# A change to a kernel

A Trainium2 kernel in raw Bass. Each change is traced through the code before it is run; then its result is given, and at the end why.

## The inputs

From the reference program:

~~~python
D_MODEL = 1024
BATCH = 1
SEQ = 1024
DEPTH = 1
CHUNK = 64
N_META = 16
N_SB_HEADS = 8
SB_HEAD_DIM = 64
SB_WIDTH = N_SB_HEADS * SB_HEAD_DIM
CONV_CHANNELS = 512
CONV_KERNEL = 31
MIX_WIDTH = SB_WIDTH + CONV_CHANNELS
IN_COLS = 3 * SB_WIDTH + 2 * CONV_CHANNELS
D_FF = ((8 * D_MODEL // 3 + 255) // 256) * 256
QUERY_BLOCK = 128
EPS = 1e-6
kernel_name = "hybrid_stickbreak_conformer_conv_block"
_drawn_inputs = setup_inputs
def setup_inputs(seed: int = 0) -> dict:
    key = jax.random.key(seed)
    ks = jax.random.split(key, 16)
    f32 = jnp.float32
    nrm = lambda k, shape, s: jax.random.normal(k, shape, f32) * s
    return {
        "x": jax.random.normal(ks[0], (BATCH, SEQ, D_MODEL), f32),
        "meta_tokens": nrm(ks[1], (N_META, D_MODEL), 1.0),
        "mix_norm_g": 1.0 + nrm(ks[2], (DEPTH, D_MODEL), 0.02),
        "w_in": nrm(ks[3], (DEPTH, D_MODEL, IN_COLS), D_MODEL ** -0.5),
        "conv_dw_w": nrm(ks[4], (DEPTH, CONV_KERNEL, CONV_CHANNELS), CONV_KERNEL ** -0.5),
        "conv_dw_b": nrm(ks[5], (DEPTH, CONV_CHANNELS), 0.02),
        "conv_ln_g": 1.0 + nrm(ks[6], (DEPTH, CONV_CHANNELS), 0.02),
        "conv_ln_b": nrm(ks[7], (DEPTH, CONV_CHANNELS), 0.02),
        "w_out": nrm(ks[8], (DEPTH, MIX_WIDTH, D_MODEL), MIX_WIDTH ** -0.5),
        "ffn_norm_g": 1.0 + nrm(ks[9], (DEPTH, D_MODEL), 0.02),
        "w_gate": nrm(ks[10], (DEPTH, D_MODEL, D_FF), D_MODEL ** -0.5),
        "w_up": nrm(ks[11], (DEPTH, D_MODEL, D_FF), D_MODEL ** -0.5),
        "w_down": nrm(ks[12], (DEPTH, D_FF, D_MODEL), D_FF ** -0.5),
        "final_norm_g": 1.0 + nrm(ks[13], (D_MODEL,), 0.02),
    }
def setup_inputs(seed=0):
    import zlib
    import numpy as np
    out = dict(_drawn_inputs(seed))
    spreads = {}
    factors = {'mix_norm_g': 4.137,
     'conv_dw_b': 3.813,
     'conv_ln_g': 15.863,
     'conv_ln_b': 36.056,
     'ffn_norm_g': 4.37,
     'final_norm_g': 20.543}
    for name, (base, spread) in spreads.items():
        noise = np.random.default_rng([zlib.crc32(name.encode()), seed]).standard_normal(out[name].shape)
        drawn = base * np.exp(spread * noise) if base else spread * noise
        out[name] = __import__('jax').numpy.asarray(drawn.astype(out[name].dtype))
    for name, factor in factors.items():
        out[name] = (out[name] * factor).astype(out[name].dtype)
    return out
~~~

## The kernel

This version passes the check below. Parts that the changes do not touch are left out, as marked.

~~~python
import math
from contextlib import ExitStack
import concourse.bass as bass
from concourse import mybir
F32 = mybir.dt.float32
F32R = mybir.dt.float32r
BF16 = mybir.dt.bfloat16
ALU = mybir.AluOpType
ACT = mybir.ActivationFunctionType
P = 128
BANK = 512
PASSES = ((0, 0), (0, 1), (1, 0))
def hybrid_block(nc, x, meta_tokens, mix_norm_g, w_in, conv_dw_w, conv_dw_b, conv_ln_g, conv_ln_b,
                 w_out, ffn_norm_g, w_gate, w_up, w_down, final_norm_g, out, v_dram):
    D = x.shape[2]
    L = x.shape[1]
    META = meta_tokens.shape[0]
    T = META + L
    KD = D // P
    TILES = L // P
    CONV_K, CH = conv_dw_w.shape[1], conv_dw_w.shape[2]
    FF = w_gate.shape[2]
    CHUNKS = FF // P // 2
    SB = w_out.shape[1] - CH
    DH = 64
    PAIRS = SB // (2 * DH)
    KB = T // P + 1
    PAD = CONV_K - 1 - META
# ... lines 29 to 40 left out
    UNITS = [(h, i) for h in range(2) for i in range(TILES)]
# ... lines 42 to 53 left out
        for _, i in UNITS:
            c.append(c[-1] + len(f(i)))
        return c
    CZ, CT = counted(z_chunks), counted(t_banks)
    NZ, NT, NU, NG = CZ[-1], CT[-1], len(UNITS), len(UNITS) // 4
    assert NZ % 2 == 0 and NT % 4 == 0
    GROUPS = ([("k", g) for g in range(3)] + [("q", g) for g in range(2)]
              + [("cg", g) for g in range(3)] + [("ca", g) for g in range(3)])
    FIRST = 5
    DVE_G = {("k", g): g for g in range(3)} | {("q", g): 3 + g for g in range(2)} | {("ca", g): 5 + g for g in range(3)}
    NP = CONV_K + 3
    ctx = ExitStack()
    with ctx:
        def sem(name):
            return ctx.enter_context(nc.semaphore(name))
        def region(name, size, *stages):
            found = []
            for tensors in stages:
                with ExitStack() as stack:
                    for n, shape, dt in tensors:
                        found.append(stack.enter_context(nc.sbuf_tensor(n, shape, dt)))
            ctx.enter_context(nc.sbuf_tensor(name, [P, size], F32))
            return found
        (hn_hi, hn_lo, wo_hi, wo_lo, gu1_hi, gu1_lo, wd_hi, wd_lo, wd_raw, act_hi, act_lo, sil, prod) = region(
            "region1", 2 * KD * T,
            [("hn_hi", [P, KD, T], F32R), ("hn_lo", [P, KD, T], F32R)],
            [("wo_hi", [P, KD, D], F32R), ("wo_lo", [P, KD, D], F32R)],
            [("gu1_hi", [P, 2, KD, P], F32R), ("gu1_lo", [P, 2, KD, P], F32R),
             ("wd_hi", [P, 2, D], F32R), ("wd_lo", [P, 2, D], F32R), ("wd_raw", [P, 2, D], F32),
# ... lines 83 to 91 left out
        (wv_hi, wv_lo, mix) = region(
            "region3", KD * L,
            [("wv_hi", [P, KD, SB], F32R), ("wv_lo", [P, KD, SB], F32R)],
            [("mix", [P, TILES, KD, P], F32)])
        (wp_hi, wp_lo, ms_hi, ms_lo, xn2, g2b, ost, gfb) = region(
            "region4", 4 * KD * P,
            [("wp_hi", [P, 2, KD, P], F32R), ("wp_lo", [P, 2, KD, P], F32R)],
            [("ms_hi", [P, 2, 4, P], F32R), ("ms_lo", [P, 2, 4, P], F32R), ("xn2", [P, D], F32),
             ("g2b", [P, D], F32)],
            [("ost", [P, 2, D], F32), ("gfb", [P, D], F32)])
        (par_nat, u_pad, u_next, acc, gu0_hi, gu0_lo) = region(
            "region5", PAD + 2 * T + 2 * L,
            [("par_nat", [NP, CH], F32)],
            [("u_pad", [P, PAD + T], F32), ("u_next", [P, T], F32), ("acc", [P, 2, L], F32)],
            [("gu0_hi", [P, 2, KD, P], F32R), ("gu0_lo", [P, 2, KD, P], F32R)])
        def keep(name, shape, dt):
            return ctx.enter_context(nc.sbuf_tensor(name, shape, dt))
# ... lines 109 to 114 left out
        par = keep("par", [P, 4, NP], F32)
        parp = keep("parp", [P, NP], F32)
        half = keep("half", [P, 1], F32)
        sumsq = keep("sumsq", [P, 3 * (TILES + 1)], F32)
        var = keep("var", [P, 3 * (TILES + 1)], F32)
        rstd = keep("rstd", [P, 3 * (TILES + 1)], F32)
# ... lines 121 to 131 left out
        xt_ready, xhi_ready, xlo_ready = sem("xt_ready"), sem("xhi_ready"), sem("xlo_ready")
# ... lines 133 to 136 left out
        pj_ready, pj_free_dve, pj_free_act = sem("pj_ready"), sem("pj_free_dve"), sem("pj_free_act")
        pj_hi = sem("pj_hi")
        k_dup, v_loaded, v_zeroed = sem("k_dup"), sem("v_loaded"), sem("v_zeroed")
        u_zeroed, u_ready, conv_step = sem("u_zeroed"), sem("u_ready"), sem("conv_step")
        z_ready, z_free, scanned, w_ready = sem("z_ready"), sem("z_free"), sem("scanned"), sem("w_ready")
        tail_zeroed, t_ready, t_copied, pv_used, pv_evac = sem("tail_zeroed"), sem("t_ready"), sem("t_copied"), sem("pv_used"), sem("pv_evac")
        ln_t, ln_stat, ln_agg, ln_var_s, ln_rstd_s, ln_norm = sem("ln_t"), sem("ln_stat"), sem("ln_agg"), sem("ln_var_s"), sem("ln_rstd_s"), sem("ln_norm")
        ln_back, ln_silu, ms_hi_s, ms_lo_s, ms_used = sem("ln_back"), sem("ln_silu"), sem("ms_hi_s"), sem("ms_lo_s"), sem("ms_used")
        wo_ready, h_ready = sem("wo_ready"), sem("h_ready")
        xres_loaded = [sem("xres_loaded0"), sem("xres_loaded1")]
        h_sumsq, h_var, h_rstd, hn_ready = sem("h_sumsq"), sem("h_var"), sem("h_rstd"), sem("hn_ready")
        ht_ready, hhi_ready, hlo_ready = sem("ht_ready"), sem("hhi_ready"), sem("hlo_ready")
        wd_loaded, dhi_done, dlo_done = sem("wd_loaded"), sem("dhi_done"), sem("dlo_done")
        g_ready, u_ready2, silu_done, prod_done = sem("g_ready"), sem("u_ready2"), sem("silu_done"), sem("prod_done")
# ... lines 151 to 156 stand in the diff
        CH_WO = CH_LOOP + 4 * (PAIRS - 1)
        CH_GU = CH_WO + KD
        def pj_bank(kind, g):
            return PJ + GROUPS.index((kind, g)) % 2
        def pj_count(kind, g, p):
            return 6 + 11 * p + GROUPS.index((kind, g)) + 1
        def used_up(kind, p):
            return pj_ready, pj_count(kind, 1 if kind == "q" else 2, p)
# ... lines 165 to 173 left out
        def _(sp):
# ... lines 175 to 208 left out
            sp.wait_ge(v_stored[0], 16 * 5)
            sp.wait_ge(v_stored[1], 16 * 4)
            sp.wait_ge(v_zeroed, 1)
            def pair_loads(p, more):
                if more:
                    load_tile(CH_LOOP + 4 * p, 0, w_in_t, CG0 + P * (p + 1))
                    load_tile(CH_LOOP + 4 * p + 1, 1, w_in_t, CA0 + P * (p + 1))
# ... lines 216 to 222 stand in the diff
                sp.dma_start(vs[0:T - FB * P, FB, :], v_dram[FB * P:T, bass.ds(P * p, P)]).then_inc(v_loaded, 16)
                sp.wait_ge(pj_free_dve, 3 + 8 * p + 3)
                sp.dma_start(kd[DH:2 * DH, :, :, :].bitcast(F32), kd[0:DH, :, :, :].bitcast(F32)).then_inc(k_dup, 16)
                if more:
# ... lines 227 to 237 left out
            for i in range(TILES):
                sp.wait_ge(ms_lo_s, 2 * i + 2)
                sp.dma_start(mix[:, i, :, :].rearrange("p k t -> p (k t)"),
                             x[0, i * P:(i + 1) * P, :]).then_inc(xres_loaded[i % 2], 16)
            sp.wait_ge(wo_ready, 2 * TILES)
            sp.wait_ge(ht_ready, TILES)
            sp.dma_start(gfb[:, :], final_norm_g.partition_broadcast(P)).then_inc(gf_loaded, 16)
            def ffn_loads(c, more):
# ... lines 246 to 252 stand in the diff
                    load_tile(CH_GU + 2 * f + 5, 1, w_up_t, P * (f + 2))
            with sp.Fori(0, CHUNKS - 1) as c:
                ffn_loads(c, True)
            ffn_loads(CHUNKS - 1, False)
            for i in range(TILES):
                sp.wait_ge(o_ready, i + 1)
                sp.dma_start(out[0, i * P:(i + 1) * P, :], ost[:, i % 2, :]).then_inc(o_stored[i % 2], 16)
            for s in o_stored:
# ... lines 261 to 266 stand in the diff
            pool.memset(half[:, :], -0.5).then_inc(consts, 1)
            pool.memset(ones[:, :], 1.0).then_inc(consts, 1)
            pool.memset(zeros[:, :], 0.0).then_inc(consts, 1)
            pool.wait_ge(consts, 6)
            pool.affine_select(out=ident[:, :], in_=ident[:, :], compare_op=ALU.not_equal, fill=1.0,
                               base=0, pattern=[[-1, P]], channel_multiplier=1).then_inc(consts, 1)
            pool.affine_select(out=ident_bf[:, :], in_=ident_bf[:, :], compare_op=ALU.not_equal, fill=1.0,
                               base=0, pattern=[[-1, P]], channel_multiplier=1).then_inc(consts, 1)
            pool.affine_select(out=mask_bf[:, :], in_=mask_bf[:, :], compare_op=ALU.is_ge, fill=0.0,
                               base=0, pattern=[[1, P]], channel_multiplier=-1).then_inc(consts, 1)
            def root(src, v, dst, scale, ready, n, v_sem, r_sem):
                pool.wait_ge(ready, n)
                pool.tensor_scalar(v, src, scale, EPS, ALU.mult, ALU.add).then_inc(v_sem, 1)
                pool.wait_ge(v_sem, n)
                rows = src.shape[0]
                pool.tensor_tensor(dst, v, half[0:rows, :], ALU.pow).then_inc(r_sem, 1)
# ... lines 283 to 285 left out
            def lo(j, slot, dst, hi):
                pool.wait_ge(whi_done, j + 1)
                pool.tensor_tensor(dst, raw[:, slot, :], hi.bitcast(F32), ALU.subtract).then_inc(wlo_done, 1)
            def wp(t, slot):
                return t[:, slot, :, :].rearrange("p k c -> p (k c)")
# ... lines 291 to 293 left out
            x_root(1)
            for t in range(2, TILES + 1):
                if t < 6:
                    lo(t - 2, t % 2, wv(wv_lo, t - 2), wv(wv_hi, t - 2))
                x_root(t)
            for j in (CH_CG0, CH_CA0, CH_K0, CH_Q0):
                lo(j, j % 2, wp(wp_lo, j % 2), wp(wp_hi, j % 2))
            pool.wait_ge(par_ready, 1)
            pool.memset(u_pad[:, 0:PAD], 0.0).then_inc(u_zeroed, 1)
            pool.wait_ge(xlo_ready, TILES + 1)
            pool.wait_ge(v_stored[0], 16 * 5)
            pool.wait_ge(v_stored[1], 16 * 4)
            pool.memset(vs[:, KB - 1, :], 0.0).then_inc(v_zeroed, 1)
            def pair(p, more):
                if more:
# ... lines 309 to 316 stand in the diff
                        for m in (2, 3):
                            lo(CH_LOOP + 4 * p + m, m % 2, wp(wp_lo, m % 2), wp(wp_hi, m % 2))
# ... lines 319 to 326 stand in the diff
                pool.wait_ge(ln_agg, i + 1)
# ... lines 328 to 339 stand in the diff
                    lo(CH_GU + 2 * f + 2 + n, n, wp(gu1_lo, n), wp(gu1_hi, n))
                if more:
                    for n in range(2):
                        lo(CH_GU + 2 * f + 4 + n, n, wp(gu0_lo, n), wp(gu0_hi, n))
                pool.wait_ge(dhi_done, c + 1)
                pool.tensor_tensor(wd_lo[:, :, :], wd_raw[:, :, :], wd_hi[:, :, :].bitcast(F32), ALU.subtract).then_inc(dlo_done, 1)
# ... lines 346 to 352 left out
        def _(act):
            def hi(j, slot, dst, wait=None):
                if wait:
                    act.wait_ge(*wait)
                act.wait_ge(raw_loaded[slot], 8 * (j - slot) + 16)
                act.activation(dst, raw[:, slot, :], ACT.Copy).then_inc(whi_done, 1)
            def wp(slot):
                return wp_hi[:, slot, :, :].rearrange("p k c -> p (k c)")
# ... lines 361 to 374 left out
            def copy_v(b):
                act.wait_ge(v_ready, b + 1)
                if b >= 2:
                    act.wait_ge(v_stored[b % 2], 16 * (b // 2))
                act.activation(v_stage[:, b % 2, :], ps[:, PV + b % 2, :], ACT.Copy).then_inc(v_copied, 1)
                act.wait_ge(v_copied, b + 1)
                if b < T // P:
                    act.dma_start(v_dram[b * P:(b + 1) * P, :], v_stage[:, b % 2, :]).then_inc(v_stored[b % 2], 16)
# ... lines 383 to 388 stand in the diff
                if t < 4:
                    j = t
                    hi(j, j % 2, wv_hi[:, 2 * j:2 * j + 2, :].rearrange("p k c -> p (k c)"))
# ... lines 392 to 394 left out
                if t == 7:
                    hi(CH_CG0, 0, wp(0))
                if t == 8:
# ... lines 398 to 411 stand in the diff
            act.wait_ge(v_stored[1], 16 * 4)
            act.wait_ge(xlo_ready, TILES + 1)
            def split_hi(kind, g, p):
# ... lines 415 to 483 stand in the diff
                act.wait_ge(ln_back, i + 1)
                for c in range(4):
                    act.activation(mix[:, i, 4 + c, :], ps[:, Z + 1, c * P:(c + 1) * P], ACT.Silu,
                                   bias=par[:, c, CONV_K + 2:CONV_K + 3],
                                   scale=par[:, c, CONV_K + 1:CONV_K + 2]).then_inc(ln_silu, 1)
            def mix_hi(i, part):
                if i and part == 0:
                    act.wait_ge(ms_used, i)
                if i and part == 1:
                    act.wait_ge(wo_ready, 2 * i)
                if part:
                    act.wait_ge(ln_silu, 4 * (i + 1))
                act.activation(ms_hi[:, part, :, :], mix[:, i, 4 * part:4 * part + 4, :], ACT.Copy).then_inc(ms_hi_s, 1)
            def square_h(i):
                act.wait_ge(h_ready, 2 * (i + 1))
                if i:
                    act.wait_ge(ht_ready, i)
                act.activation(xn2[:, :], mix[:, i, :, :].rearrange("p k t -> p (k t)"), ACT.Square,
                               accum_out=sumsq[:, TILES + 1 + i:TILES + 2 + i]).then_inc(h_sumsq, 1)
            def evac_h(i):
# ... lines 504 to 522 stand in the diff
                hi(j, n, dst[:, n, :, :].rearrange("p k c -> p (k c)"), wait)
            def silu(f):
                for tg in range(2):
                    act.wait_ge(g_ready, 2 * f + tg + 1)
                    act.wait_ge(prod_done, 2 * f)
                    act.activation(sil[:, tg * BANK:(tg + 1) * BANK], ps[:, PJ + tg, :], ACT.Silu).then_inc(silu_done, 1)
# ... lines 529 to 549 left out
            for i in range(TILES):
                act.wait_ge(d_added, 16 * (CHUNKS - 1) + 2 * (i + 1))
                if i == 0:
                    act.wait_ge(hlo_ready, TILES)
                if i >= 2:
                    act.wait_ge(o_stored[i % 2], 16 * (i // 2))
                act.activation(ost[:, i % 2, :], mix[:, i, :, :].rearrange("p k t -> p (k t)"), ACT.Square,
# ... lines 557 to 562 stand in the diff
            def norm_x(t):
                r = META if t == 0 else P
# ... lines 565 to 567 left out
                dve.scalar_tensor_tensor(out=xnorm[0:r, t % 2, :], in0=xin[0:r, t % 2, :], scalar=rstd[0:r, t:t + 1],
                                         in1=g1b[0:r, :], op0=ALU.mult, op1=ALU.mult).then_inc(xn_ready, 1)
# ... lines 570 to 586 left out
                dve.tensor_tensor(u_next[:, c0:c0 + n], ps[:, pj_bank("ca", g), 0:n], u_next[:, c0:c0 + n],
                                  ALU.mult).then_inc(pj_free_dve, 1)
            def split_lo(kind, g, p):
                c0, n = tok(kind, g)
                order = DVE_G[kind, g]
                for h in range(2):
                    dve.wait_ge(pj_hi, 10 * p + 2 * order + h + 1)
                    src = ps[DH * h:DH * h + DH, pj_bank(kind, g), 0:n]
                    if kind == "k":
                        dst, high = kd[0:DH, h, 1, c0:c0 + n], kd[0:DH, h, 0, c0:c0 + n]
                    else:
# ... lines 598 to 647 stand in the diff
                pair(p, True)
            pair(PAIRS - 1, False)
# ... lines 650 to 659 left out
            def mix_lo(i, part):
                dve.wait_ge(ms_hi_s, 2 * i + part + 1)
                dve.tensor_tensor(ms_lo[:, part, :, :], mix[:, i, 4 * part:4 * part + 4, :],
                                  ms_hi[:, part, :, :].bitcast(F32), ALU.subtract).then_inc(ms_lo_s, 1)
            def residual(i):
                dve.wait_ge(xres_loaded[i % 2], 16 * (i // 2 + 1))
                hrow = mix[:, i, :, :].rearrange("p k t -> p (k t)")
                for dh in range(2):
                    dve.wait_ge(wo_ready, 2 * i + dh + 1)
                    c = slice(dh * BANK, (dh + 1) * BANK)
                    dve.tensor_tensor(hrow[:, c], ps[:, (PJ, PV)[i % 2] + dh, :], hrow[:, c], ALU.add).then_inc(h_ready, 1)
            def norm_h(i):
# ... lines 672 to 675 left out
                dve.scalar_tensor_tensor(out=xn2[:, :], in0=mix[:, i, :, :].rearrange("p k t -> p (k t)"),
                                         scalar=rstd[:, n:n + 1], in1=g2b[:, :], op0=ALU.mult, op1=ALU.mult).then_inc(hn_ready, 1)
            def lo_h(i):
                dve.wait_ge(hhi_ready, i + 1)
                dve.tensor_tensor(hn2_lo[:, :, i * P:(i + 1) * P],
                                  ps[:, TB:TB + 2, :].rearrange("p b (k t) -> p (b k) t", k=4),
                                  hn2_hi[:, :, i * P:(i + 1) * P].bitcast(F32), ALU.subtract).then_inc(hlo_ready, 1)
# ... lines 683 to 701 stand in the diff
                for tg in range(2):
                    c = slice(tg * BANK, (tg + 1) * BANK)
                    dve.wait_ge(silu_done, 2 * f + tg + 1)
                    dve.wait_ge(u_ready2, 2 * f + tg + 1)
                    dve.wait_ge(act_lo_s, f)
                    dve.tensor_tensor(prod[:, c], sil[:, c], ps[:, Z + tg, :], ALU.mult).then_inc(prod_done, 1)
# ... lines 708 to 739 left out
            for i in range(TILES):
                for dh in range(2):
# ... lines 742 to 746 left out
                    dve.tensor_tensor(hrow, ps[:, TB + n % 4, :], hrow, ALU.add).then_inc(d_added, 1)
                if i:
                    norm_out(i - 1)
# ... lines 750 to 755 stand in the diff
                last = pe.transpose(ps[:, PJ, c * NP:(c + 1) * NP], par_nat[:, c * P:(c + 1) * P], ident[0:NP, 0:NP])
# ... lines 757 to 767 left out
            def project_v(b):
                c0 = min(b * P, T - P)
                if b == 0:
                    pe.wait_ge(wlo_done, 4)
                pe.wait_ge(xlo_ready, min(b + 2, TILES + 1))
                if b >= 2:
                    pe.wait_ge(v_copied, b - 1)
                hn, wv = (hn_hi, hn_lo), (wv_hi, wv_lo)
                for k in range(KD):
                    for s, m in PASSES:
                        last = pe.matmul(ps[:, PV + b % 2, :], hn[s][:, k, c0:c0 + P], wv[m][:, k, :],
                                         start=(k == 0 and s == m == 0), stop=(k == KD - 1 and s == 1))
# ... lines 780 to 789 stand in the diff
                    waits = []
                    if g == 0:
# ... lines 792 to 795 left out
                        waits.append((wlo_done, n + 1))
                    if idx >= 2:
                        before = GROUPS[idx - 2]
                        if loop or idx - 2 >= FIRST:
                            waits.append(freed(*before, p))
                    else:
                        waits.append(freed(*GROUPS[9 + (idx + 1) % 2], p - 1))
                    if not loop and idx == FIRST:
                        waits.append((par_ready, 1))
                    slot = 0 if kind in ("k", "cg") else 1
                    c0, n = tok(kind, g)
                    for w in waits:
                        pe.wait_ge(*w)
                    w_, hn = (wp_hi, wp_lo), (hn_hi, hn_lo)
                    for k in range(KD):
                        for s, m in PASSES:
                            last = pe.matmul(ps[:, pj_bank(kind, g), 0:n], w_[s][:, slot, k, :], hn[m][:, k, c0:c0 + n],
# ... lines 813 to 829 stand in the diff
                                             stop=(part == 1 and c0 + used <= d0))
                        lo, hi = max(d0, c0), c0 + used
                        if hi > lo:
                            last = pe.matmul(ps[:, Z + m % 2, lo - c0:hi - c0], ident_bf[:, :],
                                             mask_bf[:, lo - d0:hi - d0], start=False, stop=True)
                        last.then_inc(z_ready, 1)
                def transpose_w(n, banks):
                    h, i = UNITS[n]
                    for b in banks:
                        m = CT[n] + b
                        if b == 0:
# ... lines 841 to 847 stand in the diff
                        last.then_inc(t_ready, 1)
                def attend(n):
# ... lines 850 to 868 stand in the diff
                    if n < NU:
# ... lines 870 to 875 left out
            with pe.Fori(0, PAIRS - 1) as p:
                pair(p, True)
# ... lines 878 to 884 stand in the diff
                    last = pe.transpose(ps[:, Z, c * P:(c + 1) * P], mix[:, i, 4 + c, :], ident[:, :])
# ... lines 886 to 892 left out
            def w_out_part(i, part):
                if i == 0 and part == 0:
                    pe.wait_ge(wlo_done, CH_WO + KD)
                if i >= 2 and part == 0:
                    pe.wait_ge(h_ready, 2 * (i - 1))
                pe.wait_ge(ms_lo_s, 2 * i + part + 1)
                ms, wo = (ms_hi, ms_lo), (wo_hi, wo_lo)
                for dh in range(2):
                    for k in range(4):
                        for s, m in PASSES:
                            last = pe.matmul(ps[:, (PJ, PV)[i % 2] + dh, :], ms[s][:, part, k, :],
                                             wo[m][:, 4 * part + k, dh * BANK:(dh + 1) * BANK],
                                             start=(part == 0 and k == 0 and s == m == 0),
                                             stop=(part == 1 and k == 3 and s == 1))
                    if part:
                        last.then_inc(wo_ready, 1)
                if not part:
                    last.then_inc(ms_used, 1)
            def transpose_h(i):
                pe.wait_ge(hn_ready, i + 1)
                pe.wait_ge(hlo_ready, i)
                for k in range(KD):
                    last = pe.transpose(ps[:, TB + k // 4, (k % 4) * P:(k % 4 + 1) * P],
# ... lines 916 to 936 stand in the diff
                        for k in range(KD):
                            for s, m in PASSES:
                                last = pe.matmul(ps[:, bank, :], w_[s][:, n, k, :],
                                                 hn2[m][:, k, tg * BANK:(tg + 1) * BANK],
                                                 start=(k == 0 and s == m == 0), stop=(k == KD - 1 and s == 1))
# ... lines 942 to 948 stand in the diff
                        n = 2 * i + dh
                        if not (first and n < 4):
                            pe.wait_ge(d_added, 16 * c + n - 3)
                        for t in range(2):
                            for s, m in PASSES:
                                last = pe.matmul(ps[:, TB + n % 4, :], a[s][:, t, i * P:(i + 1) * P],
# ... lines 955 to 963 stand in the diff
            gate_up(3, 1)
            with pe.Fori(2, CHUNKS) as c:
                gate_up(2 * c, 0)
# ... lines 967 to 971 left out
def kernel(**inputs):
# ... lines 973 to 977 left out
    for name in _INS:
        a = np.ascontiguousarray(inputs[name])
        arrays[f"in_{name}"] = a
        args.append(nc.dram_tensor(f"in_{name}", a.shape, mybir.dt.from_np(a.dtype), kind="ExternalInput").ap())
# ... lines 982 to 989 left out
~~~

## The check

Each version is built for the chip and then run in the instruction-level simulator with its race detector on. The run must end, and the outputs must be finite and agree with the reference within bounds. A version can fail by a data race, a semaphore race, a deadlock, NaN or inf, wrong values, a read of memory that it has not written, or a refusal by the build. The simulator fills memory that was never written with NaN and refuses most reads of bytes that still belong to an earlier tile. The race detector takes semaphore waits and drains, with what follows from them, as order. Queue order serves between TensorE's matmuls and transposes, except in the row-tile case below; on another engine it does not order a compute instruction's write after an earlier compute instruction's read, whatever the distance. It also counts as data races, when nothing orders them, two engines on one PSUM bank and 32-partition quadrant, reads included; two matmuls from different row tiles of one tiling mode into one bank and quadrant; and two Pool instructions in which different Q7 cores both read or both write the same 16 partitions, the cores being counted from each operand's start partition. A wait on an engine's compute instruction covers its earlier compute instructions. Most reads of SBUF or PSUM bytes last written under another tensor's name are refused, padding included.

## Change 1, to the kernel above

~~~diff
--- before.py
+++ after.py
@@ -151,6 +151,10 @@
         act_hi_s, act_lo_s, d_ready, d_added = sem("act_hi_s"), sem("act_lo_s"), sem("d_ready"), sem("d_added")
         o_sumsq, o_var, o_rstd, o_ready = sem("o_sumsq"), sem("o_var"), sem("o_rstd"), sem("o_ready")
         o_stored = [sem("o_stored0"), sem("o_stored1")]
+        def past(n):
+            return n + 1
+        HELD_BACK = 2
+        EARLY = 15
         block = ctx.enter_context(nc.Block())
         CH_V, CH_CG0, CH_CA0, CH_K0, CH_Q0 = 0, 4, 5, 6, 7
         CH_LOOP = 8
@@ -216,7 +220,7 @@
                 else:
                     for k in range(2):
                         load_chunk(CH_WO + k, raw[:, k, :], w_out_t[:, k, :], k)
-                sp.wait_ge(pv_used, NT * p)
+                sp.wait_ge(pv_used, past(NT * p))
                 FB = T // P
                 sp.dma_start(vs[:, 0:FB, :], v_dram[0:FB * P, bass.ds(P * p, P)].rearrange(
                     "(b p) c -> p b c", p=P)).then_inc(v_loaded, 16)
@@ -246,7 +250,7 @@
                 f = 2 * c
                 load_tile(CH_GU + 2 * f + 2, 0, w_gate_t, P * (f + 1))
                 load_tile(CH_GU + 2 * f + 3, 1, w_up_t, P * (f + 1))
-                sp.wait_ge(dlo_done, c)
+                sp.wait_ge(dlo_done, past(c))
                 sp.dma_start(wd_raw[:, :, :], w_down_t[:, bass.ds(f, 2), :]).then_inc(wd_loaded, 16)
                 if more:
                     load_tile(CH_GU + 2 * f + 4, 0, w_gate_t, P * (f + 2))
@@ -261,6 +265,7 @@
                 sp.wait_ge(s, 16 * TILES // 2)
         @block.gpsimd
         def _(pool):
+            pool.sem_inc(dlo_done, 1)
             pool.memset(ident[:, :], 0.0).then_inc(consts, 1)
             pool.memset(ident_bf[:, :], 0.0).then_inc(consts, 1)
             pool.memset(mask_bf[:, :], -1e30).then_inc(consts, 1)
@@ -309,8 +314,11 @@
                     for n in range(2):
                         lo(CH_LOOP + 4 * p + n, n, wp(wp_lo, n), wp(wp_hi, n))
                 for n, (h, i) in enumerate(UNITS):
+                    if not more and n in (3, 11):
+                        for k in range(0, 6) if n == 3 else range(6, KD):
+                            lo(CH_WO + k, k % 2, wo_lo[:, k, :], wo_hi[:, k, :])
                     if i < 3:
-                        pool.wait_ge(t_ready, NT * p + (CT[n - 2] if n >= 3 else 0))
+                        pool.wait_ge(t_ready, past(NT * p + (CT[n - 2] if n >= 3 else 0)))
                         zero = zeros[:, :].broadcast_to([P, KB * P - width(i)])
                         pool.tensor_tensor(wbeta[:, n % 3, width(i):KB * P], zero, zero, ALU.mult).then_inc(tail_zeroed, 1)
                     if i == 2 and h == 0 and more:
@@ -319,8 +327,6 @@
             with pool.Fori(0, PAIRS - 1) as p:
                 pair(p, True)
             pair(PAIRS - 1, False)
-            for k in range(KD):
-                lo(CH_WO + k, k % 2, wo_lo[:, k, :], wo_hi[:, k, :])
             for n in range(2):
                 lo(CH_GU + n, n, wp(gu0_lo, n), wp(gu0_hi, n))
             for i in range(TILES):
@@ -328,12 +334,13 @@
                 pool.tensor_scalar(ln_var[:, i:i + 1], bn2[:, 2 * i + 1:2 * i + 2], 1.0, EPS, ALU.mult, ALU.add).then_inc(ln_var_s, 1)
                 pool.wait_ge(ln_var_s, i + 1)
                 pool.tensor_tensor(ln_rstd[:, i:i + 1], ln_var[:, i:i + 1], half[:, :], ALU.pow).then_inc(ln_rstd_s, 1)
-                if i >= 1:
-                    h_root = TILES + i
+                if i >= 2:
+                    h_root = TILES + i - 1
                     root(sumsq[:, h_root:h_root + 1], var[:, h_root:h_root + 1], rstd[:, h_root:h_root + 1],
-                         1.0 / D, h_sumsq, i, h_var, h_rstd)
-            n = 2 * TILES
-            root(sumsq[:, n:n + 1], var[:, n:n + 1], rstd[:, n:n + 1], 1.0 / D, h_sumsq, TILES, h_var, h_rstd)
+                         1.0 / D, h_sumsq, i - 1, h_var, h_rstd)
+            for i in range(TILES - 1, TILES + 1):
+                n = TILES + i
+                root(sumsq[:, n:n + 1], var[:, n:n + 1], rstd[:, n:n + 1], 1.0 / D, h_sumsq, i, h_var, h_rstd)
             def ffn(c, more):
                 f = 2 * c
                 for n in range(2):
@@ -383,6 +390,8 @@
                 else:
                     n = T - b * P
                     act.dma_start(v_dram[b * P:T, :], v_stage[P - n:P, b % 2, :]).then_inc(v_stored[b % 2], 16)
+            for s in (z_free, t_copied, pv_evac):
+                act.sem_inc(s, 1)
             square_x(0)
             square_x(1)
             for t in range(TILES + 1):
@@ -398,14 +407,21 @@
                     hi(CH_CA0, 1, wp(1))
                 if t >= 3:
                     copy_v(t - 3)
-            for b in range(TILES - 2, TILES + 1):
-                copy_v(b)
             def sigmoid_gate(p):
                 for g, (c0, n) in enumerate(ALL_TOKENS):
                     act.wait_ge(pj_ready, pj_count("cg", g, p))
                     act.activation(u_next[:, c0:c0 + n], ps[:, pj_bank("cg", g), 0:n], ACT.Sigmoid).then_inc(pj_free_act, 1)
+            def conv_input(p):
+                act.wait_ge(conv_step, past((CONV_K + 1) * p))
+                act.wait_ge(pj_free_dve, 3 + 8 * p)
+                act.activation(parp[:, :], par[:, bass.ds(p, 1), :].rearrange("p a c -> p (a c)"), ACT.Copy).then_inc(u_ready, 1)
+                act.activation(u_pad[:, PAD:PAD + T], u_next[:, :], ACT.Copy).then_inc(u_ready, 1)
             act.wait_ge(par_ready, 1)
             sigmoid_gate(-1)
+            act.wait_ge(u_zeroed, 1)
+            conv_input(0)
+            for b in range(TILES - 2, TILES + 1):
+                copy_v(b)
             hi(CH_K0, 0, wp(0), used_up("cg", -1))
             hi(CH_Q0, 1, wp(1), used_up("ca", -1))
             act.wait_ge(v_stored[0], 16 * 5)
@@ -415,69 +431,66 @@
                 c0, n = tok(kind, g)
                 act.wait_ge(pj_ready, pj_count(kind, g, p))
                 if g == 0:
-                    act.wait_ge(z_ready, NZ * p)
+                    act.wait_ge(z_ready, past(NZ * p))
                 for h in range(2):
                     dst = kd[0:DH, h, 0, c0:c0 + n] if kind == "k" else qst[0:DH, h, g * BANK:(g + 1) * BANK]
                     act.activation(dst, ps[DH * h:DH * h + DH, pj_bank(kind, g), 0:n], ACT.Copy).then_inc(pj_hi, 1)
             def pair(p, more):
-                act.wait_ge(conv_step, (CONV_K + 1) * p)
-                act.wait_ge(pj_free_dve, 3 + 8 * p)
-                act.wait_ge(u_zeroed, 1)
-                act.activation(parp[:, :], par[:, bass.ds(p, 1), :].rearrange("p a c -> p (a c)"), ACT.Copy).then_inc(u_ready, 1)
-                act.activation(u_pad[:, PAD:PAD + T], u_next[:, :], ACT.Copy).then_inc(u_ready, 1)
                 for g in range(3):
                     split_hi("k", g, p)
                 if more:
                     hi(CH_LOOP + 4 * p, 0, wp(0), used_up("k", p))
-                for g in range(2):
-                    split_hi("q", g, p)
+                split_hi("q", 0, p)
                 if more:
+                    split_hi("q", 1, p)
                     hi(CH_LOOP + 4 * p + 1, 1, wp(1), used_up("q", p))
                     act.wait_ge(u_ready, 2 * p + 2)
                     sigmoid_gate(p)
                     hi(CH_LOOP + 4 * p + 2, 0, wp(0), used_up("cg", p))
                 def sigmoids(n):
                     h, i = UNITS[n]
-                    act.wait_ge(t_ready, NT * p + (CT[n - 2] if n >= 3 else 0))
+                    act.wait_ge(t_ready, past(NT * p + (CT[n - 2] if n >= 3 else 0)))
                     chunks = z_chunks(i)
                     for c, (c0, _, used) in enumerate(chunks):
                         m = CZ[n] + c
-                        act.wait_ge(z_ready, NZ * p + m + 1)
+                        act.wait_ge(z_ready, past(NZ * p + m + 1))
                         zp = ps[:, Z + m % 2, 0:used]
                         act.activation(gq[:, n % 3, c0:c0 + used], zp, ACT.Sigmoid, scale=-SCALE)
                         act.activation(wbeta[:, n % 3, c0:c0 + used], zp, ACT.Sigmoid, scale=SCALE).then_inc(z_free, 1)
                 def copy_t(n):
                     for b, blocks in enumerate(t_banks(UNITS[n][1])):
                         m = CT[n] + b
-                        act.wait_ge(t_ready, NT * p + m + 1)
-                        act.wait_ge(pv_used, NT * p + max(m - 3, 0))
+                        act.wait_ge(t_ready, past(NT * p + m + 1))
+                        act.wait_ge(pv_used, past(NT * p + max(m - 3, 0)))
                         c = len(blocks) * P
                         act.activation(w_t[:, m % 4, 0:len(blocks), :].rearrange("p b t -> p (b t)"),
                                        ps[:, TB + m % 2, 0:c], ACT.Copy).then_inc(t_copied, 1)
                 def evac_attention(g):
                     h = g // 2
-                    act.wait_ge(pv_used, NT * p + CT[4 * g + 4])
+                    act.wait_ge(pv_used, past(NT * p + CT[4 * g + 4]))
                     act.activation(mix[DH * h:DH * h + DH, 4 * (g % 2):4 * (g % 2) + 4, bass.ds(p, 1), :].rearrange("p i a t -> p i (a t)"),
                                    ps[DH * h:DH * h + DH, PV + g % 2, :].rearrange("p (i t) -> p i t", i=4),
                                    ACT.Copy).then_inc(pv_evac, 1)
                 sigmoids(0)
                 sigmoids(1)
-                if more:
-                    hi(CH_LOOP + 4 * p + 3, 1, wp(1), used_up("ca", p))
+                if not more:
+                    split_hi("q", 1, p)
                 for n in range(NU):
                     if n + 2 < NU:
                         sigmoids(n + 2)
                     copy_t(n)
+                    if n == 0 and more:
+                        conv_input(p + 1)
+                        hi(CH_LOOP + 4 * p + 3, 1, wp(1), used_up("ca", p))
                     if n % 4 == 0 and n:
                         evac_attention(n // 4 - 1)
-                    if not more and n >= NU - KD:
-                        k = n - (NU - KD)
-                        hi(CH_WO + k, k % 2, wo_hi[:, k, :], used_up("q", p))
+                    if not more and n < KD:
+                        hi(CH_WO + n, n % 2, wo_hi[:, n, :], used_up("q", p))
                 evac_attention(NG - 1)
             with act.Fori(0, PAIRS - 1) as p:
                 pair(p, True)
             pair(PAIRS - 1, False)
-            act.wait_ge(conv_step, (CONV_K + 1) * PAIRS)
+            act.wait_ge(conv_step, past((CONV_K + 1) * PAIRS))
             for n in range(2):
                 hi(CH_GU + n, n, gu0_hi[:, n, :, :].rearrange("p k c -> p (k c)"))
             def ln_silu_of(i):
@@ -504,19 +517,19 @@
                 act.wait_ge(ht_ready, i + 1)
                 act.activation(hn2_hi[:, :, i * P:(i + 1) * P],
                                ps[:, TB:TB + 2, :].rearrange("p b (k t) -> p (b k) t", k=4), ACT.Copy).then_inc(hhi_ready, 1)
-            act.wait_ge(pv_evac, NG * PAIRS)
+            act.wait_ge(pv_evac, past(NG * PAIRS))
             mix_hi(0, 0)
-            ln_silu_of(0)
-            mix_hi(0, 1)
             for i in range(TILES):
+                if i >= 2:
+                    evac_h(i - 2)
+                ln_silu_of(i)
+                mix_hi(i, 1)
+                if i >= 1:
+                    square_h(i - 1)
                 if i + 1 < TILES:
                     mix_hi(i + 1, 0)
-                    ln_silu_of(i + 1)
-                if i >= 1:
-                    evac_h(i - 1)
-                if i + 1 < TILES:
-                    mix_hi(i + 1, 1)
-                square_h(i)
+            evac_h(TILES - 2)
+            square_h(TILES - 1)
             evac_h(TILES - 1)
             act.wait_ge(wo_ready, 2 * TILES)
             def ffn_hi(j, n, dst, wait):
@@ -557,6 +570,7 @@
                                accum_out=sumsq[:, 2 * TILES + 1 + i:2 * TILES + 2 + i]).then_inc(o_sumsq, 1)
         @block.vector
         def _(dve):
+            dve.sem_inc(conv_step, 1)
             dve.wait_ge(consts, 6)
             dve.wait_ge(par_t, 1)
             dve.tensor_copy(par[:, :, :], ps[:, PJ, 0:4 * NP].rearrange("p (c n) -> p c n", c=4)).then_inc(par_ready, 1)
@@ -598,50 +612,59 @@
                         dst, high = qst[DH:2 * DH, h, g * BANK:(g + 1) * BANK], qst[0:DH, h, g * BANK:(g + 1) * BANK]
                     last = dve.tensor_tensor(dst, src, high.bitcast(F32), ALU.subtract)
                 last.then_inc(pj_free_dve, 1)
+            def tap(p, j):
+                base = (CONV_K + 1) * p
+                if j == 0:
+                    dve.wait_ge(u_ready, 2 * p + 2)
+                    dve.tensor_scalar(acc[:, 0, :], u_pad[:, 0:L], parp[:, 0:1], parp[:, CONV_K:CONV_K + 1],
+                                      ALU.mult, ALU.add).then_inc(conv_step, 1)
+                elif j == 1:
+                    dve.tensor_scalar(acc[:, 1, :], u_pad[:, 1:1 + L], parp[:, 1:2], None, ALU.mult).then_inc(conv_step, 1)
+                elif j < CONV_K:
+                    dve.wait_ge(conv_step, past(base + j - 1))
+                    dve.scalar_tensor_tensor(out=acc[:, j % 2, :], in0=u_pad[:, j:j + L], scalar=parp[:, j:j + 1],
+                                             in1=acc[:, j % 2, :], op0=ALU.mult, op1=ALU.add).then_inc(conv_step, 1)
+                else:
+                    dve.wait_ge(conv_step, past(base + CONV_K))
+                    dve.tensor_tensor(mix[:, :, bass.ds(4 + p, 1), :].rearrange("p i a t -> p i (a t)"),
+                                      acc[:, 0, :].rearrange("p (i t) -> p i t", i=TILES),
+                                      acc[:, 1, :].rearrange("p (i t) -> p i t", i=TILES), ALU.add).then_inc(conv_step, 1)
+            def some_taps(p, taps, n):
+                for _ in range(n):
+                    if taps:
+                        tap(p, taps.pop(0))
             for g in range(3):
                 glu(g, -1)
+            for j in range(EARLY):
+                tap(0, j)
             def pair(p, more):
-                def tap(j):
-                    base = (CONV_K + 1) * p
-                    if j == 0:
-                        dve.wait_ge(u_ready, 2 * p + 2)
-                        dve.tensor_scalar(acc[:, 0, :], u_pad[:, 0:L], parp[:, 0:1], parp[:, CONV_K:CONV_K + 1],
-                                          ALU.mult, ALU.add).then_inc(conv_step, 1)
-                    elif j == 1:
-                        dve.tensor_scalar(acc[:, 1, :], u_pad[:, 1:1 + L], parp[:, 1:2], None, ALU.mult).then_inc(conv_step, 1)
-                    elif j < CONV_K:
-                        dve.wait_ge(conv_step, base + j - 1)
-                        dve.scalar_tensor_tensor(out=acc[:, j % 2, :], in0=u_pad[:, j:j + L], scalar=parp[:, j:j + 1],
-                                                 in1=acc[:, j % 2, :], op0=ALU.mult, op1=ALU.add).then_inc(conv_step, 1)
-                    else:
-                        dve.wait_ge(conv_step, base + CONV_K)
-                        dve.tensor_tensor(mix[:, :, bass.ds(4 + p, 1), :].rearrange("p i a t -> p i (a t)"),
-                                          acc[:, 0, :].rearrange("p (i t) -> p i t", i=TILES),
-                                          acc[:, 1, :].rearrange("p (i t) -> p i t", i=TILES), ALU.add).then_inc(conv_step, 1)
-                taps = iter(range(CONV_K + 1))
-                def some_taps(n):
-                    for _ in range(n):
-                        j = next(taps, None)
-                        if j is not None:
-                            tap(j)
-                for kind, g in GROUPS if more else GROUPS[:FIRST]:
-                    some_taps(3)
+                def evac(kind, g):
                     if kind in "kq":
                         split_lo(kind, g, p)
                     elif kind == "ca":
                         glu(g, p)
+                rest = list(range(EARLY, CONV_K + 1))
+                groups = GROUPS if more else GROUPS[:FIRST]
+                for kind, g in groups[:-1]:
+                    some_taps(p, rest, 2)
+                    evac(kind, g)
+                early = list(range(EARLY))
                 for n, (h, i) in enumerate(UNITS):
                     w = width(i)
-                    if not more:
-                        some_taps(2)
-                    dve.wait_ge(z_free, NZ * p + CZ[n + 1])
+                    dve.wait_ge(z_free, past(NZ * p + CZ[n + 1]))
                     dve.tensor_tensor_scan(out=gq[:, n % 3, 0:w][:, ::-1],
                                            data0=gq[:, n % 3, 0:w][:, ::-1], data1=ones_row(w),
                                            initial=1.0, op0=ALU.mult, op1=ALU.mult).then_inc(scanned, 1)
                     dve.wait_ge(scanned, NU * p + n + 1)
                     dve.tensor_tensor(wbeta[:, n % 3, 0:w - 1], wbeta[:, n % 3, 0:w - 1], gq[:, n % 3, 1:w],
                                       ALU.mult).then_inc(w_ready, 1)
-                some_taps(CONV_K)
+                    if n == 0:
+                        evac(*groups[-1])
+                    elif more:
+                        some_taps(p + 1, early, 1)
+                    else:
+                        some_taps(p, rest, 1)
+                some_taps(p, rest, CONV_K)
             def ones_row(w):
                 return ones[:, 0:1].broadcast_to([P, w])
             with dve.Fori(0, PAIRS - 1) as p:
@@ -683,19 +706,20 @@
             ln_stats(0)
             mix_lo(0, 0)
             ln_normalise(0)
-            mix_lo(0, 1)
             for i in range(TILES):
+                if i >= 1:
+                    residual(i - 1)
+                if i >= 2:
+                    lo_h(i - 2)
+                mix_lo(i, 1)
                 if i + 1 < TILES:
                     ln_stats(i + 1)
                     ln_normalise(i + 1)
                     mix_lo(i + 1, 0)
                 if i >= 1:
                     norm_h(i - 1)
-                if i + 1 < TILES:
-                    mix_lo(i + 1, 1)
-                if i >= 1:
-                    lo_h(i - 1)
-                residual(i)
+            residual(TILES - 1)
+            lo_h(TILES - 2)
             norm_h(TILES - 1)
             lo_h(TILES - 1)
             def products(f):
@@ -750,6 +774,8 @@
             norm_out(TILES - 1)
         @block.tensor
         def _(pe):
+            for s in (z_ready, t_ready, pv_used):
+                pe.sem_inc(s, 1)
             pe.wait_ge(consts, 9)
             pe.wait_ge(par_loaded, 64)
             for c in range(4):
@@ -780,10 +806,8 @@
                 last.then_inc(v_ready, 1)
             for t in range(TILES + 1):
                 transpose_x(t)
-                if t >= 2:
+                if t >= 2 and t < TILES:
                     project_v(t - 2)
-            for b in range(TILES - 1, TILES + 1):
-                project_v(b)
             def groups(p, which, loop):
                 for kind, g in which:
                     idx = GROUPS.index((kind, g))
@@ -813,17 +837,21 @@
                                              start=(k == 0 and s == m == 0), stop=(k == KD - 1 and s == 1))
                     last.then_inc(pj_ready, 1)
             groups(-1, GROUPS[FIRST:], False)
+            for b in range(TILES - 2, TILES + 1):
+                project_v(b)
             def pair(p, more):
-                groups(p, GROUPS if more else GROUPS[:FIRST], True)
+                todo = GROUPS if more else GROUPS[:FIRST]
+                groups(p, todo[:-1], True)
                 def scores(n):
                     h, i = UNITS[n]
                     if n == 0:
                         pe.wait_ge(k_dup, 16 * (p + 1))
-                        pe.wait_ge(pj_free_dve, 3 + 8 * p + 5)
+                    if i % 4 == 0 and h == 0:
+                        pe.wait_ge(pj_free_dve, 3 + 8 * p + 4 + i // 4)
                     d0 = META + i * P
                     for c, (c0, cols, used) in enumerate(z_chunks(i)):
                         m = CZ[n] + c
-                        pe.wait_ge(z_free, NZ * p + max(m - 1, 0))
+                        pe.wait_ge(z_free, past(NZ * p + max(m - 1, 0)))
                         for part in range(2):
                             last = pe.matmul(ps[:, Z + m % 2, 0:cols], qst[:, h, i * P:(i + 1) * P],
                                              kd[:, h, part, c0:c0 + cols], start=(part == 0),
@@ -841,7 +869,7 @@
                             pe.wait_ge(w_ready, NU * p + n + 1)
                             if i < 3:
                                 pe.wait_ge(tail_zeroed, 6 * p + 3 * h + i + 1)
-                        pe.wait_ge(t_copied, NT * p + max(m - 1, 0))
+                        pe.wait_ge(t_copied, past(NT * p + max(m - 1, 0)))
                         for j, kb in enumerate(t_banks(i)[b]):
                             last = pe.transpose(ps[:, TB + m % 2, j * P:(j + 1) * P],
                                                 wbeta[:, n % 3, kb * P:(kb + 1) * P], ident[:, :])
@@ -850,19 +878,20 @@
                     h, i = UNITS[n]
                     g = n // 4
                     if n % 4 == 0:
-                        pe.wait_ge(pv_evac, NG * p + max(g - 1, 0))
+                        pe.wait_ge(pv_evac, past(NG * p + max(g - 1, 0)))
                     if n == 0:
                         pe.wait_ge(v_loaded, 32 * (p + 1))
                     for b, blocks in enumerate(t_banks(i)):
                         m = CT[n] + b
-                        pe.wait_ge(t_copied, NT * p + m + 1)
+                        pe.wait_ge(t_copied, past(NT * p + m + 1))
                         for j, kb in enumerate(blocks):
                             last = pe.matmul(ps[DH * h:DH * h + DH, PV + g % 2, (i % 4) * P:(i % 4 + 1) * P],
                                              vs[:, kb, DH * h:DH * h + DH], w_t[:, m % 4, j, :],
                                              start=(kb == 0), stop=(kb == i + 1))
                         last.then_inc(pv_used, 1)
-                scores(0)
-                scores(1)
+                for n in range(HELD_BACK):
+                    scores(n)
+                groups(p, todo[-1:], True)
                 for n in range(NU + 1):
                     if n + 2 < NU:
                         scores(n + 2)
@@ -878,7 +907,7 @@
             pair(PAIRS - 1, False)
             def ln_forward(i):
                 if i == 0:
-                    pe.wait_ge(conv_step, (CONV_K + 1) * PAIRS)
+                    pe.wait_ge(conv_step, past((CONV_K + 1) * PAIRS))
                 else:
                     pe.wait_ge(ln_norm, i)
                 for c in range(4):
@@ -916,21 +945,24 @@
                                         xn2[:, k * P:(k + 1) * P], ident[:, :])
                 last.then_inc(ht_ready, 1)
             ln_forward(0)
+            w_out_part(0, 0)
             ln_backward(0)
             for i in range(TILES):
                 if i + 1 < TILES:
                     ln_forward(i + 1)
-                w_out_part(i, 0)
+                if i:
+                    w_out_part(i, 0)
+                w_out_part(i, 1)
+                if i >= 1:
+                    transpose_h(i - 1)
                 if i + 1 < TILES:
                     ln_backward(i + 1)
-                if i >= 1:
-                    transpose_h(i - 1)
-                w_out_part(i, 1)
-            transpose_h(TILES - 1)
-            def gate_up(f, slot):
+            def gate_up(f, slot, before_second=None):
                 hn2 = (hn2_hi, hn2_lo)
                 pe.wait_ge(wlo_done, CH_GU + 2 * f + 2)
                 for tg in range(2):
+                    if tg and before_second:
+                        before_second()
                     for n, (bank, s_, free) in enumerate(((PJ + tg, g_ready, silu_done), (Z + tg, u_ready2, prod_done))):
                         pe.wait_ge(free, 2 * f)
                         w_ = (gu_hi[slot], gu_lo[slot])
@@ -942,7 +974,7 @@
                         last.then_inc(s_, 1)
             def down(c, first):
                 pe.wait_ge(act_lo_s, 2 * c + 2)
-                pe.wait_ge(dlo_done, c + 1)
+                pe.wait_ge(dlo_done, past(c + 1))
                 a, w_ = (act_hi, act_lo), (wd_hi, wd_lo)
                 for i in range(TILES):
                     for dh in range(2):
@@ -955,9 +987,11 @@
                                                  w_[m][:, t, dh * BANK:(dh + 1) * BANK],
                                                  start=(t == 0 and s == m == 0), stop=(t == 1 and s == 1))
                         last.then_inc(d_ready, 1)
-            pe.wait_ge(hlo_ready, TILES)
-            pe.wait_ge(h_ready, 2 * TILES)
-            gate_up(0, 0)
+            def last_tile():
+                transpose_h(TILES - 1)
+                pe.wait_ge(hlo_ready, TILES)
+            pe.wait_ge(hlo_ready, TILES // 2)
+            gate_up(0, 0, last_tile)
             gate_up(1, 1)
             gate_up(2, 0)
             down(0, True)
~~~

### Trace

1. The hunks in order, effects only.
- Setup: adds `past(n)` = n+1, `HELD_BACK = 2`, `EARLY = 15`.
- SP: the `pv_used` and `dlo_done` waits are shifted by one.
- Pool: `sem_inc(dlo_done, 1)`; `t_ready` waits shifted; `wo_lo` subtractions move into the last pair at units 3 and 11; the h roots run one tile later.
- Act prologue: `sem_inc` of `z_free`, `t_copied`, `pv_evac`; the last three `copy_v` move behind `sigmoid_gate(-1)`; new `conv_input`, with `conv_input(0)` before `hi(CH_K0...)`.
- Act pair: `conv_input(p + 1)` and the fourth weight split move after `copy_t(0)`; q1 of the last pair is split after `sigmoids(1)`; `wo_hi` moves to units 0-7.
- Act tail: `evac_h` and `square_h` reordered.
- DVE: `sem_inc(conv_step, 1)`; `tap` takes p; 15 early taps; the last group is evacuated after unit 0; the tail is reordered.
- PE: `sem_inc` of `z_ready`, `t_ready`, `pv_used`; the last two `project_v` move behind the first groups (b=7, 8 printed by the range `TILES - 2`, with the loop stopping at b=5, so b=6..8); the last group of each pair goes after `scores(1)`; the tail and `gate_up(0)` are reordered.

2. Shifted counts. `conv_step` starts at 1, and tap j≥2 waits `past(base + j - 1)`. With p=0, j=2 that is 2, which is the initial 1 plus tap 0. Tap 2 reads `acc[:, 0]`, which tap 0 wrote. The count matches. At j=31 the wait is `past(31)` = 32, which is the initial 1 plus 31 taps. `z_free`, `t_ready` and `pv_used` each gain one at the start on the engine that later increments them, and the printed waits all gain one. Waits in left-out lines cannot be checked.

3. Taps across pairs. `rest` holds 15..31, which is 17 taps. A full pair runs 10 groups with two taps each, 20 slots, so `rest` is empty before the units. Units 1..15 then issue the 15 `early` taps of p+1. Does tap 0 of p+1 overwrite `acc[:, 0]` while the final add of p may still be reading? It waits `u_ready` 2(p+1)+2, which comes from `conv_input(p + 1)`, and that waited `past(32 * (p + 1))`. The final add is therefore complete, and this closes. In the last pair, 4 groups take 8 taps and 15 units take the other 9.

4. The held group in a full pair is ca2. PE issues it after `scores(0)` and `scores(1)`, whose chunks are m=0 and m=1 and wait on `z_free` only for `past(NZ * p)`. DVE evacuates ca2 after unit 0. Act's `conv_input(p + 1)` waits `pj_free_dve` 3+8(p+1), which ca2 completes, and the only Act work DVE needs before that is `sigmoids(0)` and the cg sigmoids, both issued earlier. No cycle here.

5. The held group in the last pair is q1. `scores` for h=0, i=0 waits 3+8p+4, that is k0..k2 and q0; i=4 waits one more, q1. Tiles 0-3 read q columns 0..511, which are q0. `scores(4)` is issued after the q1 group. Closed by `pe.wait_ge(pj_free_dve, 3 + 8 * p + 4 + i // 4)`.

6. `wo` splits in the last pair. `wo_hi` lies over `hn_hi`; its writes wait `used_up("q", p)`, after the last projection. Pool at unit 3 subtracts chunks 0..5 while Act splits chunks 0..5 at its units 0..5, whose `copy_t` needs only the tail zeros of units 0-2, already issued. Chunks 6 and 7 are split at Act units 6 and 7; Pool takes them at unit 11. Their loads need slots released by chunks 4 and 5, assuming `load_chunk` gates on `wlo_done` (left out). Unit 8's tail is zeroed by Pool before unit 11. No cycle shows.

7. Act prologue: what must have happened before `u_zeroed` reaches 1? Act now issues:
`sigmoid_gate(-1)`
`act.wait_ge(u_zeroed, 1)`
`conv_input(0)`
three `copy_v`
`hi(CH_K0, 0, wp(0), used_up("cg", -1))`
`hi(CH_Q0, 1, wp(1), used_up("ca", -1))`.
Pool issues, in contiguous printed lines:
`for j in (CH_CG0, CH_CA0, CH_K0, CH_Q0): lo(j, ...)`
`pool.wait_ge(par_ready, 1)`
`pool.memset(u_pad[:, 0:PAD], 0.0).then_inc(u_zeroed, 1)`.
Each `lo` begins with `pool.wait_ge(whi_done, j + 1)`.

8. Numbers for that pair of queues. `whi_done` is incremented once per `hi`. Before the `u_zeroed` wait Act issues chunks 0..3 (`wv`), CH_CG0 = 4 at t=7 and CH_CA0 = 5 at t=8, six increments. Pool passes `lo(4)` at 5 and `lo(5)` at 6. `lo(6)`, for CH_K0, needs `whi_done` >= 7. The seventh increment is `hi(CH_K0...)`, which sits behind Act's wait on `u_zeroed`. The `u_zeroed` increment sits behind Pool's `lo(6)` and `lo(7)`.

9. Could a hidden line break this cycle? Chunk indices 0..5 are all assigned to `hi` calls in the prologue loop, and index 6 has its own printed `hi` after the wait; a hidden extra increment would misnumber every later `lo`. The memset printed on Pool is the producer of `u_zeroed`, and the semaphore starts at 0. Both waits stop their own queues. Before the change Act met the `u_zeroed` wait inside `pair`, after `hi(CH_K0)` and `hi(CH_Q0)`, so Pool could get through both `lo` calls first. The move reverses that order.

10. What the others do. DVE runs `glu(0..2, -1)` and then `tap(0, 0)`, which waits `u_ready` >= 2 from `conv_input(0)`, never issued. PE finishes the cg/ca groups, projects b=6 and b=7 and stops at b=8 on `v_copied` >= 7: Act's t loop ends with `copy_v(5)`, six copies. SP stops in its own waits, `v_stored[0]` >= 80 among them, since `copy_v(6)` and `copy_v(8)` do not run. No engine supplies either missing increment.

11. The tail. PE now runs `w_out_part(0, 0)` before `ln_backward(0)`; Act's `mix_hi(0, 0)` precedes `ln_silu_of(0)` and DVE's `mix_lo(0, 0)` precedes `ln_normalise(0)`, so its inputs do not depend on the later step. `gate_up(0, 0, last_tile)` with tg=0 reads columns 0..511, tiles 0-3, covered by `hlo_ready` >= 4. This part lies beyond the point where the run stops.

12. Weighing. The one certain fault is the cycle between Act's `act.wait_ge(u_zeroed, 1)` and Pool's `lo(CH_K0, ...)`. It depends on no timing and is met before the first pair. No race or uninitialised read shows ahead of it. The forecast is a deadlock in the prologue, with Act at `u_zeroed` and Pool at `whi_done` >= 7.

Verdict before the run: it deadlocks (chance of passing: 3 in 100).

### Result

The version failed with a data race.

~~~text
RaceCondition: Single-core race (core 0)
READ(hn_lo) without proper synchronization with prior op WRITE(hn_lo) which is DVE instruction #18, but this READ is only synchronized with DVE instructions through #17.
Prior Instruction I-1610 : DVE TensorTensor wait:S[xhi_ready]>=8 out=[dt.float32r@hn_lo_set+784:[[8320, 128], [1040, 8], [1, 128]]] in=[dt.float32@ps_set+1024:[[4096, 128], [1, 1024]], dt.float32@hn_hi_set+784:[[8320, 128], [1040, 8], [1, 128]]] op=AluOpType.subtract  update:S[xlo_ready]++1
Current Instruction I-2793 :  PE Matmult out=[dt.float32@ps_set+512:[[4096, 128], [1, 344]]] in=[dt.float32r@hn_lo_set+696:[[8320, 128], [1, 344]], dt.float32r@wp_hi_set:[[2048, 128], [1, 128]]] start_tensor_calc=False stop_tensor_calc=False tile_size=(128, 128) tile_position=(0, 0) 
~~~

## Trying a fix

The message: PE's matmul reads `hn_lo` columns 696 to 1039, the third token group, while DVE's write of columns 784 to 911 is uncovered. That write is the eighth `xlo_ready` increment (token tile 7). After the change PE calls `project_v` only up to b=5 before `groups(-1, ...)`; its printed wait stops at `xlo_ready` 7. The waits for 8 and 9 moved behind the groups with `project_v(6)` and later, so tile 8 is open too. PE needs `xlo_ready` >= TILES + 1 before the groups; one wait there covers cg and ca and leaves the projections late. Steps 7 to 9 also name a real cycle on `u_zeroed`, which this race preceded; the `u_pad` memset must come before Pool's `lo` for CH_K0, since Act must stay behind the zeroing.

~~~diff
--- before.py
+++ after.py
@@ -302,8 +302,10 @@
                     lo(t - 2, t % 2, wv(wv_lo, t - 2), wv(wv_hi, t - 2))
                 x_root(t)
-            for j in (CH_CG0, CH_CA0, CH_K0, CH_Q0):
+            for j in (CH_CG0, CH_CA0):
                 lo(j, j % 2, wp(wp_lo, j % 2), wp(wp_hi, j % 2))
             pool.wait_ge(par_ready, 1)
             pool.memset(u_pad[:, 0:PAD], 0.0).then_inc(u_zeroed, 1)
+            for j in (CH_K0, CH_Q0):
+                lo(j, j % 2, wp(wp_lo, j % 2), wp(wp_hi, j % 2))
             pool.wait_ge(xlo_ready, TILES + 1)
             pool.wait_ge(v_stored[0], 16 * 5)
@@ -837,4 +839,5 @@
                                              start=(k == 0 and s == m == 0), stop=(k == KD - 1 and s == 1))
                     last.then_inc(pj_ready, 1)
+            pe.wait_ge(xlo_ready, TILES + 1)
             groups(-1, GROUPS[FIRST:], False)
             for b in range(TILES - 2, TILES + 1):
~~~

The new wait covers all nine tiles, and the ninth increment needs only transposes that PE has already issued, so it should close no cycle. Pool reaches the memset after six `whi_done` increments, all ahead of Act's `u_zeroed` wait; the `lo` order and counts stay. The remaining risk is a fault in the reordered pairs or the tail, which the early stop hid and which partly rests on left-out waits. The printed counts there appear consistent. Chance of passing: 80 in 100.

The patched version passed the check.

The run confirms that both edits together pass, though not on a chip. The new wait cures the race. "PE needs `xlo_ready` >= TILES + 1 before the groups" is stricter than the race asks. Groups g=0 and g=1 read columns 0 to 695, and the wait for 7 already covers columns 0 to 783. A wait inside `groups` ahead of the first g=2 would therefore cover the reads too; that form was not run. The `u_pad` edit was not tested alone. "Act must stay behind the zeroing" is too strong: Act writes from PAD on, and DVE's tap 0 reads the zeros, so DVE could wait instead. The ninth `xlo_ready` also needs Act's high half, not "only transposes".

## Why change 1 failed

The message supplies the rule: the read must be synchronized with the write that produced it. PE and DVE are independent engines, which the Trainium skill's big-picture page says synchronize only through semaphores. Before the change b=7 and b=8 ran ahead of the groups, and `min(b + 2, TILES + 1)` gave the groups their cover. A chip could multiply by bytes not yet written, so it could be harmed too.

The trace in hindsight. Step 10's "PE finishes the cg/ca groups" looks only at whether PE's waits are met; it never asks whether the `hn` operands of the groups were ready. Step 1 listed the moved `project_v` calls, but no step asked which wait moved with them. Its words "the last two" and "b=7, 8 printed by the range `TILES - 2`" are also false: the new range gives b=6, 7 and 8, so three calls move, as its own closing "b=6..8" says. Evaluating `min(b + 2, TILES + 1)` at b=5 against the 1040 columns that the groups read would have raised the race before the run. Step 12's "No race or uninitialised read shows ahead of it" is false for the same reason, and so is its "The one certain fault". Step 4's "the only Act work DVE needs before that" leaves out the `split_hi` calls, whose `pj_hi` counts `split_lo` waits for; Act issues them earlier too, so that step's conclusion stands.

The cycle in steps 7 to 9 recounts correctly. No run met it: the race stopped the first simulation, and the patched version, which passed, no longer has it, because its memset stands before the `lo` calls for CH_K0 and CH_Q0.

To carry over. When work is moved behind other work on the same engine, list the semaphore waits it carried and recompute, for each instruction that now runs earlier, the highest value already waited for against the bytes it reads or writes. Do this even after a certain deadlock is found, since a race on an earlier instruction is reported first.
